# A change to a kernel

A Trainium2 kernel in raw Bass. Each change is traced through the code before it is run; then its result is given, and at the end why.

## The inputs

From the reference program:

~~~python
D_MODEL = 1024
BATCH = 1
SEQ = 256
DEPTH = 1
CHUNK = 64
Q_BLOCK = 128
SB_HEADS = 8
SB_HEAD_DIM = D_MODEL // SB_HEADS
SB_WIDTH = SB_HEADS * SB_HEAD_DIM
RET_HEADS = 4
RET_KEY_DIM = D_MODEL // RET_HEADS
RET_VAL_DIM = D_MODEL // RET_HEADS
RET_QK_WIDTH = RET_HEADS * RET_KEY_DIM
RET_WIDTH = RET_HEADS * RET_VAL_DIM
ROPE_BASE = 10000.0
EPS = 1e-6
SPLIT_SIZES = (SB_WIDTH, SB_WIDTH, SB_WIDTH, SB_WIDTH,
               RET_QK_WIDTH, RET_QK_WIDTH, RET_WIDTH, RET_WIDTH,
               D_MODEL, D_MODEL)
IN_COLS = sum(SPLIT_SIZES)
SPLIT_POINTS = tuple(int(v) for v in np.cumsum(SPLIT_SIZES)[:-1])
MLA_HEADS = 8
QK_NOPE = 64
QK_ROPE = 32
QK_HEAD = QK_NOPE + QK_ROPE
V_HEAD = 64
Q_LORA = 256
KV_LORA = 128
ROPE_THETA = 10000.0
RWKV_HEADS = 8
RWKV_HEAD = 64
RWKV_DIM = RWKV_HEADS * RWKV_HEAD
DECAY_LORA = 64
AAA_LORA = 64
GATE_LORA = 128
GN_EPS = 64e-5
PEER_HEADS = 8
N_KEYS = 128
N_EXPERTS = N_KEYS * N_KEYS
D_KEY = 256
HALF_KEY = D_KEY // 2
TOPK = 16
def setup_inputs(seed=0):
    out = dict(first_inputs(seed))
    for name, value in second_inputs(seed + 1).items():
        if name != "x":
            out[name + "_2"] = value
    return out
def setup_inputs(seed=0):
    import zlib
    import numpy as np
    out = dict(_drawn_inputs(seed))
    spreads = {}
    factors = {'b_merge': 8.0,
     'sb_q_gain': 8.0,
     'sb_k_gain': 8.0,
     'ret_out_gain': 3.529,
     'norm_mix_2': 5.083,
     'q_a_norm_2': 64.0,
     'w_uq_2': 17.644,
     'kv_a_norm_2': 64.0,
     'q_norm_2': 64.0,
     'k_norm_2': 64.0,
     'w_decay_up_2': 64.0,
     'w_aaa_up_2': 3.545,
     'aaa_base_2': 5.002,
     'k_k_2': 64.0,
     'k_a_2': 7.525,
     'r_k_2': 4.091,
     'ln_x_w_2': 64.0,
     'ln_x_b_2': 200.0,
     'norm_ffn_2': 39.168,
     'w_ukv_2': 5.022,
     'w_o_mla_2': 4.987,
     'decay_base_2': 8.0,
     'w_query_2': 8.0,
     'sub_keys1_2': 8.0,
     'sub_keys2_2': 8.0,
     'expert_down_2': 8.0,
     'expert_up_2': 8.0}
    for name, (base, spread) in spreads.items():
        noise = np.random.default_rng([zlib.crc32(name.encode()), seed]).standard_normal(out[name].shape)
        drawn = base * np.exp(spread * noise) if base else spread * noise
        out[name] = __import__('jax').numpy.asarray(drawn.astype(out[name].dtype))
    for name, factor in factors.items():
        out[name] = (out[name] * factor).astype(out[name].dtype)
    return out
~~~

## The kernel

This version passes the check below. Parts that the changes do not touch are left out, as marked.

~~~python
from contextlib import ExitStack
import numpy as np
import concourse.bass as bass
from concourse import mybir
from concourse.alu_op_type import AluOpType as ALU
F32 = mybir.dt.float32
I32 = mybir.dt.int32
U32 = mybir.dt.uint32
F32R = mybir.dt.float32r
ACT = mybir.ActivationFunctionType
AX = mybir.AxisListType.X
P = 128
S = 256
TT = S // P
# ... lines 15 to 22 left out
RH, RN = 8, 64
RD = RH * RN
# ... lines 25 to 30 left out
HALF = [slice(0, 64), slice(64, 128)]
T01, T1 = slice(0, 2 * P), slice(2 * P, 3 * P)
def constants():
# ... lines 34 to 51 left out
    first = {k: np.asarray(v, np.float32) for k, v in c.items()}
    w = np.arange(RN)[None, :]
    sl = s % RN
    rate = -np.exp(-0.5)
    same = s // RN == t // RN
    c = {"upto": rate * ((s <= t) & same), "below": rate * ((s < t) & same),
         "ends": rate * np.stack([r // RN == 0, r // RN == 1], 1),
# ... lines 59 to 69 left out
    return first, second
def pack(tables):
    at, where = 0, {}
# ... lines 73 to 78 left out
        self.used, self.at = [0] * 8, {}
    def use(self, key, b):
        assert key not in self.at, key
        self.at[key] = (b, self.used[b])
# ... lines 83 to 94 left out
def program(nc, ctx, I, out):
# ... lines 96 to 138 left out
    shifted, lora_in, ones_set = sem("shifted"), sem("lora_in"), sem("ones_set")
    kk_raw, kk_squared, kk_summed, kk_rooted = (
        sem("kk_raw"), sem("kk_squared"), sem("kk_summed"), sem("kk_rooted"))
    kk_ready, bonus_raw, bonus_ready = sem("kk_ready"), sem("bonus_raw"), sem("bonus_ready")
    decay_up, keys_decayed = sem("decay_up"), sem("keys_decayed")
    chains_ready = sem("chains_ready")
    gates2_ready, blocks_masked, level_masked = sem("gates2_ready"), sem("blocks_masked"), sem("level_masked")
# ... lines 146 to 164 left out
    def fill(key, b):
        b, n = psum.use(key, b)
        if n:
            pe.wait_ge(free[b], n)
        return bank[b]
    def filled(key):
        return full[psum.at[key][0]]
    def emptied(key):
        return free[psum.at[key][0]]
    def held(eng, key):
        b, n = psum.at[key]
        eng.wait_ge(full[b], n + 1)
        return bank[b]
    def clear(eng, key):
        b, n = psum.at[key]
        eng.wait_ge(free[b], n + 1)
    side_next, block_next = [0], [0]
    def side(key):
        side_next[0] += 1
        return fill(key, 4 + (side_next[0] - 1) % 4)
# ... lines 185 to 200 left out
    def table(name):
        src, where = (I["first"], I["first_at"]) if name in I["first_at"] else (I["second"], I["second_at"])
        at, n = where[name]
# ... lines 204 to 234 left out
    def tiles_of(x):
        return [x[:, t, k * P:(k + 1) * P] for t in range(TT) for k in range(x.shape[2] // P)]
# ... lines 237 to 285 left out
    strict, incl, id64, a0 = (carve(n, RN) for n in ("strict", "incl", "id64", "a0"))
    levels = carve("levels", 6 * RN)
# ... lines 288 to 327 left out
    RW = carve("RW", TT, 3 * RD + 256)
    beta, kappa = carve("beta", TT, RD), carve("kappa", TT, RD)
    arT = carve("arT", 4, 2, S)
    betaT, kappaT = carve("betaT", 4, S), carve("kappaT", 4, S)
# ... lines 332 to 335 left out
    sg, a_, kk, kx = (carve(n, TT, RD) for n in ("sg", "a", "kk", "kx"))
# ... lines 337 to 339 left out
    states = carve("states", 4, 4, RN)
    U = hT_flat[:, TT * RD:].rearrange("p (t n) -> p t n", t=TT)
    r_, k_, v_ = (RW[:, :, j * RD:(j + 1) * RD] for j in range(3))
    y = P2[:, :, MLA_IN:MLA_IN + RD]
    g_ = P2[:, :, MLA_IN + RD:MLA_IN + 2 * RD]
    NM = P2[:, :, MLA_IN + 2 * RD:MLA_IN + 3 * RD]
    rho = NM
    NMv = NM.rearrange("p t (h n) -> p t h n", h=RH)
    vh = v_.rearrange("p t (h n) -> p t h n", h=RH)
    cursor[0] = temps
    AT, BT, D1, D2, XI, YI, T1_ = (carve(n, TT, RH, RN) for n in ("AT", "BT", "D1", "D2", "XI", "YI", "T1_"))
# ... lines 351 to 353 left out
    odds = [range(q, RH, 2) for q in range(2)]
    ks, bonus, ys = stat[:, 64:80], stat[:, 80:96], stat[:, 96:112]
    ksv, ysv, bonus_h = (x.rearrange("p (t h) -> p t h", t=TT) for x in (ks, ys, bonus))
# ... lines 357 to 360 left out
    def by_head(x):
        return x.rearrange("p t (h d) -> p t h d", h=RH)
    def each(x):
        return x.unsqueeze(3).broadcast_to([P, TT, RH, RN])
    def mask(x, n=RH):
        return x.unsqueeze(1).broadcast_to([P, n, RN])
    def chunk(t, cp):
        return slice((2 * t + cp) * RN, (2 * t + cp + 1) * RN)
# ... lines 369 to 388 left out
    for j, at in enumerate((4 * 4 * D, 5 * 4 * D, 0, 4 * D)):
# ... lines 390 to 400 left out
    HALVES, PAIRS = 4, 2
    cursor[0] = gelu_at + 4 * KEPT * S
    iota, tokens = carve("iota_keys", P), carve("tokens", TT)
    keys, keysT = carve("keys", 2, P), carve("keysT", 2, P)
    qT, sc = carve("qT", 2 * PEER_H, S), carve("sc", TH, 2, N_KEYS)
    peer_tmp = carve("peer_tmp", TT, D)
    s_now, s_rest = carve("s_now", HALVES, N_KEYS), carve("s_rest", HALVES, N_KEYS)
    best, which = carve("best", HALVES, TOPK), carve("which", HALVES, TOPK, dt=U32)
    cand, cand_rest = carve("cand", PAIRS, TOPK, TOPK), carve("cand_rest", PAIRS, TOPK * TOPK)
    best_sum, which_sum = carve("best_sum", PAIRS, TOPK), carve("which_sum", PAIRS, TOPK, dt=U32)
    TP = TT * PAIRS
    top_v, top_at = carve("top_v", TP, TOPK), carve("top_at", TP, TOPK, dt=U32)
    top_key = carve("top_key", TP, 2, TOPK, dt=U32)
    gate_norm = carve("gate_norm", TP)
    rank_u, rank = carve("rank_u", 2, TP, TOPK, dt=U32), carve("rank", 2, TP, TOPK)
    key_of, sel_key = carve("key_of", 2, TP, TOPK), carve("sel_key", 2, TP, TOPK)
# ... lines 417 to 424 stand in the diff
    def pe_turn(tag, tiles, size=4):
        for k in range(len(tiles) // size):
            pe_turn_bank(tag, tiles, k, size)
    def pe_features(tag, tmp, base, t):
        pe.wait_ge(normed, base + t + 1)
        for k in range(0, KT, 4):
            b = fill((tag, t, k // 4), 4 + 2 * t + k // 4)
            for n in range(4):
                m = pe.transpose(b[:, n * P:(n + 1) * P], tmp[:, t, (k + n) * P:(k + n + 1) * P], ident)
            m.then_inc(filled((tag, t, k // 4)), 1)
    def pe_sums(key, lhs, w, t, aside=None):
        b = block_next[0]
        block_next[0] = (b + 1) % 4
        sums = fill(key, b)[:, 0:w.shape[2]]
        for k in range(w.shape[1]):
            if aside and k == 5:
# ... lines 441 to 444 left out
    def pe_three(o, lhs, lhs_high, rhs, rhs_high, start, stop):
        pe.matmul(o, lhsT=lhs_high.bitcast(F32R), rhs=rhs_high.bitcast(F32R), start=start, stop=False,
                  skip_group_check=True)
        pe.matmul(o, lhsT=lhs_high.bitcast(F32R), rhs=rhs.bitcast(F32R), start=False, stop=False,
                  skip_group_check=True)
        return pe.matmul(o, lhsT=lhs.bitcast(F32R), rhs=rhs_high.bitcast(F32R), start=False, stop=stop,
                         skip_group_check=True)
    def pe_halves(name, hi, lo, t, halves):
        i = chunk_at[name]
        key = (*name, 0, t)
        if key not in psum.at:
            b = block_next[0]
            block_next[0] = (b + 1) % 4
            fill(key, b)
        sums = bank[psum.at[key][0]]
        for half in halves:
            h = 2 * i + half
            pe.wait_ge(w_low_made, h)
            for k in range(KT // 2):
                at = (slice(None), half * KT // 2 + k, slice(t * P, (t + 1) * P))
# ... lines 465 to 478 left out
    def pe_first_half():
        pe.wait_ge(half_in[0], 16)
        for t in range(TT):
            b = block_next[0]
            block_next[0] = (b + 1) % 4
            sums = fill(("in", 0, 0, t), b)
            for k in (0, 1):
                clear(pe, ("h1", t, k))
            for k in range(KT // 2):
                m = pe.matmul(sums, lhsT=h_raw[t][:, k, :], rhs=half_view(0)[:, k, :], start=(k == 0), stop=False,
                              skip_group_check=True)
        m.then_inc(half_done, 1)
    def pe_ada_row(r, b):
        row = fill(("ada", r), b)[0:1, :]
# ... lines 493 to 498 left out
    def pe_sb_turn(i, j):
        b = fill(("sbT", i, j), 4 + j)
# ... lines 501 to 505 left out
    def pe_sb_score(i, j):
        z, q, k = fill(("sbz", i, j), 6 + j), sb_T[j][:, 0, :], sb_T[j][:, 1, :]
        clear(pe, ("sbT", i, j))
        pe.matmul(z[:, T01], lhsT=k[:, 0:P], rhs=q, start=True, stop=False, skip_group_check=True)
        pe.matmul(z[:, T1], lhsT=k[:, P:], rhs=q[:, P:], start=False, stop=False,
                  skip_group_check=True).then_inc(filled(("sbz", i, j)), 1)
    def pe_sb_keep(i, j):
        z = fill(("sbk", i, j), 6 + j)
        pe.matmul(z[:, T01], lhsT=negtri, rhs=sb_p[j][:, T01], start=False, stop=False, skip_group_check=True)
        pe.matmul(z[:, P:2 * P], lhsT=negones, rhs=sb_p[j][:, T1], start=False, stop=False, skip_group_check=True)
        pe.matmul(z[:, T1], lhsT=negtri, rhs=sb_p[j][:, T1], start=False, stop=True,
                  skip_group_check=True).then_inc(filled(("sbk", i, j)), 1)
    def pe_sb_weigh(i, j):
        o, w = fill(("sbo", i, j), 6 + j), sb_w[j]
# ... lines 520 to 524 left out
    def pe_ret_turn(i, j):
        pe.wait_ge(ret_rotated, 2 * i + j + 1)
        for qk in range(2):
            b = fill(("retT", i, j, qk), 4 + 2 * j + qk)
# ... lines 529 to 532 left out
    def pe_ret_score(i, j):
        z, q, k = fill(("retz", i, j), 4 + 2 * j), ret_T[j][:, 0], ret_T[j][:, 1]
        clear(pe, ("retT", i, j, 1))
        for h in range(2):
            pe.matmul(z[:, T01], lhsT=k[:, h, 0:P], rhs=q[:, h, :], start=(h == 0), stop=False, skip_group_check=True)
            m = pe.matmul(z[:, T1], lhsT=k[:, h, P:], rhs=q[:, h, P:], start=False, stop=(h == 1), skip_group_check=True)
        m.then_inc(filled(("retz", i, j)), 1)
    def pe_ret_weigh(i, j):
        o, w = fill(("reto", i, j), 5 + 2 * j), ret_w[j]
# ... lines 542 to 546 left out
    def pe_first_block():
# ... lines 548 to 551 left out
        for x in range(40):
# ... lines 553 to 564 left out
            if x == 39:
                for j in range(2):
                    clear(pe, ("sbo", 3, j))
                pe_turn("oaT", tiles_of(P1[:, :, G_, :]))
# ... lines 569 to 577 left out
    def pe_merge():
        b = side(("modT",))
        pe.wait_ge(mod_in, 64)
        pe.transpose(b[:, 0:48], mod_rows[0:48, :], ident[0:48, 0:48]).then_inc(filled(("modT",)), 1)
        for c in range(2):
            for t in range(TT):
# ... lines 584 to 586 left out
                if c and t:
                    pe_halves(("sb", 1), oa_hi, oa_lo, 1, (0,))
                    pe.wait_ge(ret_done, 1)
                    pe_turn("obT", tiles_of(ret_o))
# ... lines 591 to 593 left out
        for c in range(2):
            for t in range(TT):
# ... lines 596 to 598 left out
                if c and t:
                    for k, n in ((0, 1), (2, 2)):
                        pe.wait_ge(merged_half, n)
                        pe_turn_bank("mT", tiles_of(merged1), k)
                    pe_halves(("ret", 1), h_hi, h_lo, 1, (0,))
                    pe.wait_ge(merged_half, 3)
                    pe_turn_bank("mT", tiles_of(merged1), 1)
# ... lines 606 to 612 left out
        pe_turn_bank("mT", tiles_of(merged1), 3)
# ... lines 614 to 619 left out
    def pe_mla_turn(i, j):
        b = fill(("mlaT", i, j), 4 + j)
# ... lines 622 to 626 left out
    def pe_mla_score(i, j):
        z, T = fill(("mlaz", i, j), 4 + j), mla_T[j][0:QH].rearrange("p a n -> p (a n)")
# ... lines 629 to 631 left out
    def pe_mla_keys(i, j):
        b = fill(("mlak", i, j), 4 + j)
# ... lines 634 to 637 left out
    def pe_mla_weigh(i, j):
        o, w = fill(("mlao", i, j), 4 + j), mla_s[j]
# ... lines 640 to 643 left out
    def pe_mla():
# ... lines 645 to 651 left out
        pe_turn("latT", tiles_of(lat), size=3)
# ... lines 653 to 679 left out
        pe_turn("omT", tiles_of(om))
    def pe_rwkv():
        for j, n in ((3, 256), (1, CW), (0, CW), (2, CW)):
            for t in range(TT):
                clear(pe, ("rw", j, 0, t))
                b = side(("shift", j, t))
                at = slice(MLA_IN + j * CW, MLA_IN + j * CW + n)
# ... lines 687 to 692 left out
        for t in range(TT):
            b, x = side(("ldT", t)), RW[:, t, 3 * RD:]
# ... lines 695 to 698 left out
        for w in range(2):
            for t in range(TT):
                if w == 0:
                    clear(pe, ("ldT", t))
                tok = slice(t * P, (t + 1) * P)
                pe.matmul(side(("low", t, w)), lhsT=ldT[0:65, w, tok], rhs=lora[0:65, w, :], start=True,
                          stop=True).then_inc(filled(("low", t, w)), 1)
        for t in range(TT):
            clear(pe, ("low", t, 0))
            pe.matmul(side(("upto", t)), lhsT=upto, rhs=sg[:, t, :], start=True,
                      stop=True).then_inc(filled(("upto", t)), 1)
            pe.matmul(side(("below", t)), lhsT=below, rhs=sg[:, t, :], start=True,
                      stop=True).then_inc(filled(("below", t)), 1)
        b = side(("gend",))
        for p in range(4):
            for t in range(TT):
                m = pe.matmul(b[:, 4 * p + 2 * t:4 * p + 2 * t + 2], lhsT=sg[:, t, p * P:(p + 1) * P], rhs=ends,
                              start=True, stop=True)
        m.then_inc(filled(("gend",)), 1)
        for t in range(TT):
            pe.matmul(side(("gateup", t)), lhsT=gdT[:, t * P:(t + 1) * P], rhs=w_gate, start=True,
                      stop=True).then_inc(filled(("gateup", t)), 1)
        for n, (tag, x) in enumerate((("alphaT", alpha), ("rhoT", rho), ("kappaT", kappa), ("betaT", beta))):
# ... lines 722 to 728 stand in the diff
            pe_pairs("ab", betaT, t, (2 * t, 2 * t + 1))
            for q in range(2):
                b = fill(("xi", t, q), 4 + 2 * t + q)
                for h in odds[q]:
                    for cp in range(2):
                        m = pe.matmul(b[HALF[cp], h // 2 * RN:(h // 2 + 1) * RN],
                                      lhsT=arT[HALF[q], h // 2, 0, chunk(t, cp)],
                                      rhs=betaT[HALF[q], h // 2, chunk(t, cp)], start=True, stop=True)
# ... lines 737 to 743 stand in the diff
            for h in odds[q]:
                for cp in range(2):
                    o = b[HALF[cp], h // 2 * P:h // 2 * P + P].rearrange("p (a n) -> p a n", a=2)
# ... lines 747 to 779 stand in the diff
        side_next[0] = 0
        for t in range(TT):
            b = side(("bv", t))
            for h in range(RH):
                for rows in HALF:
                    m = pe.matmul(b[rows, h * RN:(h + 1) * RN], lhsT=BT[rows, t, h, :], rhs=vh[rows, t, h, :],
                                  start=True, stop=True)
            m.then_inc(filled(("bv", t)), 1)
            for cp in range(2):
                b = side(("w", t, cp))
                for h in range(RH):
                    m = pe.matmul(b[HALF[h % 2], h // 2 * RN:(h // 2 + 1) * RN],
                                  lhsT=alpha[HALF[cp], t, h * RN:(h + 1) * RN], rhs=YI[HALF[cp], t, h, :],
                                  start=True, stop=True)
                m.then_inc(filled(("w", t, cp)), 1)
            b = side(("u0", t))
            clear(pe, ("bv", t))
            for h in range(RH):
                for rows in HALF:
                    m = pe.matmul(b[rows, h * RN:(h + 1) * RN], lhsT=YI[rows, t, h, :], rhs=T1_[rows, t, h, :],
                                  start=True, stop=True)
            m.then_inc(filled(("u0", t)), 1)
        for t in range(TT):
            for cp in range(2):
                clear(pe, ("w", t, cp))
        for c in range(4):
            t, rows = c // 2, HALF[c % 2]
            for q in range(2):
                b = side(("ws", c, q))
                pe.wait_ge(state_ready, c + 1)
                for h in odds[q]:
                    m = pe.matmul(b[rows, h // 2 * RN:(h // 2 + 1) * RN], lhsT=WT[HALF[q], h // 2, chunk(t, c % 2)],
                                  rhs=states[HALF[q], c, h // 2, :], start=True, stop=True)
                m.then_inc(filled(("ws", c, q)), 1)
# ... lines 814 to 845 stand in the diff
        for part in range(2):
            for t in range(TT):
                pe_block(("o_mla",), omT, t, part, 2)
        pe.wait_ge(y_done, 1)
        pe_turn("yT", tiles_of(y))
        for k in range(2):
            clear(pe, ("yT", k))
        for part in range(2):
            for t in range(TT):
                pe_block(("o_rwkv",), yT, t, part, 2)
        pe.wait_ge(merged_half, 8)
        pe_turn("m2T", tiles_of(merged2))
        for k in range(4):
            clear(pe, ("m2T", k))
        pe_block(("out2", 0), hT, 0)
        pe_block(("out2", 1), hT, 0)
# ... lines 862 to 864 left out
    def pe_query():
# ... lines 866 to 869 left out
        b = fill(("keysT",), 4)
# ... lines 871 to 882 left out
    def pe_query_tokens(half, aside=None):
        name = ("query", 0)
        w, tok = chunk_view(name), slice(half * P, (half + 1) * P)
# ... lines 886 to 889 left out
        sums = fill((*name, 0, half), b)
# ... lines 891 to 898 left out
    def pe_query_whole(c, aside):
# ... lines 900 to 902 left out
        for t in range(2):
            b = block_next[0]
            block_next[0] = (b + 1) % 4
            sums = fill((*name, 0, t), b).rearrange("p (a n) -> p a n", a=2)
# ... lines 907 to 914 left out
    def pe_query_split(c):
        name = ("query", c)
        lo, hi = q_low[c - 2], q_high[c - 2]
        for half in range(2):
# ... lines 919 to 921 left out
            for t in range(2):
                if half == 0:
                    b = block_next[0]
                    block_next[0] = (b + 1) % 4
                    fill((*name, 0, t), b)
                sums = bank[psum.at[(*name, 0, t)][0]].rearrange("p (a n) -> p a n", a=2)
                for k2 in range(2):
                    for k in range(4 * half, 4 * half + 4):
                        at = (slice(None), k, slice((2 * t + k2) * P, (2 * t + k2 + 1) * P))
# ... lines 931 to 938 left out
    def pe_score(c, t):
# ... lines 940 to 946 left out
        b = side(("score", c, t))
# ... lines 948 to 953 left out
    def pe_tile_turn(n):
        pe.wait_ge(down_in[n % 3], 16 * (n // 3 + 1))
        for k4 in range(2):
            b = fill(("turn", n, k4), turn_banks[n % 3][k4])
# ... lines 958 to 960 left out
    def pe_tile_down(n):
        b = fill(("down", n), 6 + n % 2)[:, 0:S]
# ... lines 963 to 968 left out
    def pe_up_part(p, b):
        t, at = b // 2, slice(b % 2 * CW, (b % 2 + 1) * CW)
# ... lines 971 to 984 left out
    def pe_experts():
# ... lines 986 to 991 left out
        for b in range(4):
            fill(("acc", b), b)
# ... lines 994 to 1005 left out
    def v_turn(tag, dst, n, size=4):
        for k in range(0, n, 2):
            b = held(v, (tag, k))
            v.tensor_copy(dst(k * size, size), b[:, 0:size * P].rearrange("p (k n) -> p k n", k=size)
                          ).then_inc(emptied((tag, k)), 1)
    def by_tile(dst, n):
        return lambda k, c: dst[:, k % n:k % n + c, (k // n) * P:(k // n + 1) * P]
    def v_rstd(dst, sums, count):
        v.wait_ge(count[0], count[1])
        v_own.settle(v.reciprocal(dst, sums))
# ... lines 1016 to 1029 left out
    def v_take(key, dst):
        b = held(v, key)
        v.tensor_copy(dst, b[:, 0:dst.shape[1]]).then_inc(emptied(key), 1)
# ... lines 1033 to 1063 left out
    def v_high(dst, src):
        return v.tensor_copy(dst.bitcast(F32R), src)
    def v_low(dst, src, high):
        return v.tensor_tensor(dst.bitcast(F32R), src, high, ALU.subtract)
# ... lines 1068 to 1070 left out
    def v_turn_split(tag, hi, lo, n, banks=range(4)):
        for m, k in enumerate(banks):
            b = held(v, (tag, k))
            at = (slice(None), slice(k % 2 * 4, k % 2 * 4 + 4), slice(k // 2 * P, (k // 2 + 1) * P))
# ... lines 1075 to 1137 left out
    def v_first_block():
# ... lines 1139 to 1147 left out
        for t in range(TT):
            for k in range(2):
                v.wait_ge(h_rounded, 2 * t + k + 1)
                at = (slice(None), slice(4 * k, 4 * k + 4), slice(t * P, (t + 1) * P))
# ... lines 1152 to 1196 left out
    def v_gated(name, part, t, gate, to, merged, aside, count):
        at = slice(part * CW, (part + 1) * CW)
# ... lines 1199 to 1213 left out
    def v_merge():
# ... lines 1215 to 1259 left out
        for c in range(2):
            at = slice(c * CW, (c + 1) * CW)
# ... lines 1262 to 1304 left out
    def v_rope(dst, x, heads):
# ... lines 1306 to 1318 left out
        v.tensor_copy(dst[:, :, :, 0:R], p)
        v_own.settle(v.tensor_copy(dst[:, :, :, R:], q))
# ... lines 1321 to 1329 left out
    def v_mla_score(i, j):
# ... lines 1331 to 1333 left out
        for t, at in enumerate((slice(0, P), slice(P, 3 * P))):
# ... lines 1335 to 1346 left out
    def v_mla():
# ... lines 1348 to 1355 left out
        v_turn("latT", by_tile(latT, 3), 2, 3)
# ... lines 1357 to 1375 left out
        for dst, src, f, x, n, at in ((qh, Qv, 0, q_gain[:, 0:NOPE], NOPE, 0), (qh, Qv, 1, q_gain[:, NOPE:], ROPE, NOPE),
                                      (kh, KVv, 2, k_gain[:, 0:NOPE], NOPE, 0)):
            d = dst[:, :, :, at:at + n]
# ... lines 1379 to 1407 left out
        v_turn("omT", by_tile(omT, 4), 2)
    def v_rwkv():
# ... lines 1410 to 1414 left out
        for j, n in ((3, 256), (1, CW), (0, CW), (2, CW)):
            for t in range(TT):
                b = held(v, ("shift", j, t))
                v.tensor_tensor(RW[:, t, j * CW:j * CW + n], b[:, 0:n], mu[:, j * CW:j * CW + n],
                                ALU.mult).then_inc(emptied(("shift", j, t)), 1)
            if j == 0:
                v.wait_ge(shifted, 4)
                v.tensor_tensor(kk, k_, both(vec["k_k_2"]), ALU.mult).then_inc(kk_raw, 1)
        for t in range(TT):
            b = held(v, ("ldT", t))
            v.tensor_copy(ldT[0:64, :, t * P:(t + 1) * P], b[0:64, 0:2 * P].rearrange("p (w n) -> p w n", w=2))
            v.tensor_copy(gdT[:, t * P:(t + 1) * P], b[:, 2 * P:3 * P]).then_inc(emptied(("ldT", t)), 1)
        v.wait_ge(kk_squared, 1)
        v.tensor_reduce(ksv, by_head(alpha), AX, ALU.add).then_inc(kk_summed, 1)
        v.wait_ge(kk_rooted, 1)
        v_own.settle(v.tensor_scalar(ks, ks, 1e-12, None, ALU.max))
        v_own.settle(v.reciprocal(ks, ks))
        v.tensor_tensor(by_head(kk), by_head(kk), each(ksv), ALU.mult).then_inc(kk_ready, 1)
        for t in range(TT):
# ... lines 1434 to 1439 stand in the diff
        v.tensor_tensor(alpha, alpha, kk, ALU.mult).then_inc(chains_ready, 1)
        v.wait_ge(decay_up, 2)
        v.tensor_tensor(rho, rho, r_, ALU.mult).then_inc(chains_ready, 1)
        for t in range(TT):
            clear(v, ("upto", t))
# ... lines 1445 to 1454 stand in the diff
            for q in range(2):
                o = held(v, ("ab", t, q)).rearrange("p (h a n) -> p h a n", h=4, a=2)
                m = v.tensor_tensor(AT[:, t, q:RH:2, :], o[:, :, 0, :], mask(strict, 4), ALU.mult)
            v_own.settle(m)
            for q in range(2):
                b = held(v, ("xi", t, q))
                v.tensor_tensor(XI[:, t, q:RH:2, :], b[:, 0:4 * RN].rearrange("p (h n) -> p h n", h=4),
                                mask(a0, 4), ALU.mult).then_inc(emptied(("xi", t, q)), 1)
            v_own.settle(v.tensor_tensor(YI[:, t], AT[:, t], mask(levels[:, 0:RN]), ALU.mult))
            clear(v, ("xi", t, 1))
# ... lines 1465 to 1471 stand in the diff
    def v_kb(t):
        for q in range(2):
            o = held(v, ("kb", t, q)).rearrange("p (h a n) -> p h a n", h=4, a=2)
            v.tensor_tensor(BT[:, t, q:RH:2, :], o[:, :, 0, :], mask(strict, 4), ALU.mult)
# ... lines 1476 to 1483 stand in the diff
                                ALU.mult).then_inc(level_masked, 1)
            if i == 1:
                v_kb(1)
            if i == 2:
                v.wait_ge(bonus_raw, 1)
                v.tensor_tensor(y, y, both(vec["r_k_2"]), ALU.mult).then_inc(bonus_raw, 1)
            if i == 3:
                v.wait_ge(bonus_raw, 2)
                v.tensor_reduce(bonus_h, by_head(y), AX, ALU.add).then_inc(bonus_ready, 1)
            for t in range(TT):
                for tag, dst in (("x", XI), ("y", YI))[i // 4:]:
# ... lines 1495 to 1500 stand in the diff
                b = held(v, ("w", t, cp))
                v.tensor_copy(WT[:, :, chunk(t, cp)], b[:, 0:4 * RN].rearrange("p (a n) -> p a n", a=4)
                              ).then_inc(emptied(("w", t, cp)), 1)
        v.memset(states[:, 0], 0.0).then_inc(state_ready, 1)
        clear(v, ("u0", 1))
        for c in range(4):
            t, rows = c // 2, HALF[c % 2]
            for q in range(2):
                b = held(v, ("ws", c, q))
                uq, u0q = (x[rows, t, :].rearrange("p (h n) -> p h n", h=RH)[:, q:RH:2, :] for x in (U, u0))
                v.tensor_tensor(uq, u0q, b[rows, 0:4 * RN].rearrange("p (h n) -> p h n", h=4),
                                ALU.subtract).then_inc(emptied(("ws", c, q)), 1)
            if c == 3:
                break
            b = held(v, ("s", c))
            v.tensor_tensor(states[:, c + 1], b[:, 0:4 * RN].rearrange("p (a n) -> p a n", a=4), states[:, c],
                            ALU.add).then_inc(emptied(("s", c)), 1)
            clear(v, ("s", c))
            v.tensor_tensor(states[:, c + 1], states[:, c + 1], Gend[:, :, c:c + 1].broadcast_to([P, 4, RN]),
                            ALU.mult).then_inc(state_ready, 1)
            v.wait_ge(state_ready, c + 2)
        for t in range(TT):
            clear(v, ("yd", t))
            for q in range(2):
                b = held(v, ("ys", t, q))
                yq = by_head(y)[:, t, q:RH:2, :]
                v.tensor_tensor(yq, yq, b[:, 0:4 * RN].rearrange("p (h n) -> p h n", h=4),
                                ALU.add).then_inc(emptied(("ys", t, q)), 1)
        for q in range(2):
            clear(v, ("ys", 1, q))
    def v_mix():
        v_own.settle(v.tensor_reduce(ysv, by_head(y), AX, ALU.add))
        v_own.settle(v.tensor_scalar(ys, ys, -1.0 / RN, None, ALU.mult))
# ... lines 1534 to 1536 left out
        v_rstd(ys, ys, (y_rooted, 1))
# ... lines 1538 to 1541 left out
        v_own.settle(v.tensor_tensor(y, y, v_, ALU.add))
        v.tensor_tensor(y, y, g_, ALU.mult).then_inc(y_done, 1)
        v_turn("yT", by_tile(yT, 4), 2)
# ... lines 1545 to 1551 left out
        v_turn("m2T", by_tile(hT, KT), 4)
        v.wait_ge(gt_in, 16)
        for c in range(2):
            at = slice(c * CW, (c + 1) * CW)
# ... lines 1556 to 1560 left out
        for c in range(2):
            at = slice(c * CW, (c + 1) * CW)
# ... lines 1563 to 1574 left out
    def v_query_low(t):
        tok = slice(t * P, (t + 1) * P)
# ... lines 1577 to 1585 left out
    def v_query_split(n):
        w, at = chunk_view(("query", 2 + n // 2)), slice(4 * (n % 2), 4 * (n % 2) + 4)
# ... lines 1588 to 1602 left out
    def v_top(c, t, part):
# ... lines 1604 to 1620 left out
        else:
            v_eight(range(PAIRS), cand_rest, best_sum, 8)
            v_places(range(PAIRS), best_sum, which_sum, cand_rest)
            rows = slice(PAIRS * t, PAIRS * (t + 1))
# ... lines 1625 to 1634 left out
    def v_picks(c, part, ts=range(TT)):
        n, rows = PAIRS * len(ts), slice(PAIRS * ts.start, PAIRS * ts.stop)
# ... lines 1637 to 1654 left out
        else:
            v_own.settle(v.scalar_tensor_tensor(rank[:, 0, rows], sel_key[:, 0, rows], float(N_KEYS), sel_key[:, 1, rows],
                                                ALU.mult, ALU.add))
            for t in ts:
                own = slice(PAIRS * t, PAIRS * (t + 1))
# ... lines 1660 to 1665 left out
    def v_tile_turn(n):
        for k4 in range(2):
            key, at = ("turn", n, k4), slice(4 * k4, 4 * k4 + 4)
# ... lines 1669 to 1710 left out
    def v_experts():
# ... lines 1712 to 1722 left out
        for t in range(TT):
            for half in range(2):
                at = slice(half * CW, (half + 1) * CW)
# ... lines 1726 to 1728 left out
    v_first_block()
    v_merge()
    v_mla()
    v_rwkv()
    v_invert()
    v_states()
    v_mix()
    v_query()
    v_choose()
    v_experts()
    def a_load(dst, src, count):
        a.dma_start(dst, src, allow_slow_non_contiguous=True).then_inc(count, 16)
    def a_take(key, dst):
        b = held(a, key)
        a.copy(dst, b[:, 0:dst.shape[1]]).then_inc(emptied(key), 1)
    def a_turn(tag, dst, n, size=4):
        for k in range(1, n, 2):
# ... lines 1746 to 1751 stand in the diff
        a.activation(tmp[:, t, :], X[:, t, :], ACT.Square, accum_out=stat[:, t:t + 1]).then_inc(squared, 1)
        a.wait_ge(squared, base + t + 1)
        a_root(stat[:, 2 + t:3 + t], stat[:, t:t + 1], D, 1, rooted)
    def a_ada_store(x):
        if x in row_at:
            r = row_at[x]
            clear(a, ("ada", r))
            a.dma_start(mod_dram[:, mod_at[r]:mod_at[r] + CW], ada_b[r % 2][0:1, :]).then_inc(mod_out[r % 2], 16)
    def a_first_loads():
        for name, ap in (("negtri", negtri), ("negones", negones), ("lt", lt), ("ltbias", ltbias)):
            a_load(ap, table(name), first_in)
        for name, ap in (("cos", cos1), ("sin", sin1)):
            a_load(ap, table(name).rearrange("p (t n) -> p t n", t=TT), first_in)
        a_load(decay, table("decay").rearrange("p (h n) -> p h n", h=RET_H), first_in)
        a_load(sbgain[:, 0:1], I["sb_q_gain"].rearrange("a p -> p a"), first_in)
        a_load(sbgain[:, 1:2], I["sb_k_gain"].rearrange("a p -> p a"), first_in)
# ... lines 1768 to 1780 left out
        for n, (at, g) in enumerate(((0, 0), (16, 3))):
# ... lines 1782 to 1797 left out
    def a_ret_turn(i, j):
        b = held(a, ("retT", i, j, 1))
        a.copy(ret_T[j][:, 1, :, :], b.rearrange("p (h n) -> p h n", h=2)).then_inc(emptied(("retT", i, j, 1)), 1)
    def a_ret_weigh(i, j):
        o = held(a, ("reto", i, j))
        h = 2 * i + j
        a.copy(P1[:, :, RQ, h * RET_D:(h + 1) * RET_D], o.rearrange("p (t d) -> p t d", t=TT)
               ).then_inc(emptied(("reto", i, j)), 1)
    def a_split(h):
# ... lines 1807 to 1810 left out
        a.copy(w_hi[w_high_at[h]].bitcast(F32R), half_view(h)).then_inc(w_high, 1)
    def a_turn_split(tag, hi, banks=range(4)):
        for k in banks:
            b = held(a, (tag, k))
            at = (slice(None), slice(k % 2 * 4, k % 2 * 4 + 4), slice(k // 2 * P, (k // 2 + 1) * P))
            a.copy(hi[at].bitcast(F32R), b.rearrange("p (k n) -> p k n", k=4)).then_inc(turn_high, 1)
    def a_first_block():
# ... lines 1818 to 1822 left out
        for t in range(TT):
            for k in range(2):
                clear(a, ("h1", t, k))
                at = (slice(None), slice(4 * k, 4 * k + 4), slice(t * P, (t + 1) * P))
                a.copy(h_hi[at].bitcast(F32R), h_raw[t][:, 4 * k:4 * k + 4, :]).then_inc(h_rounded, 1)
# ... lines 1828 to 1936 left out
    def a_mla_turn(i, j):
        if j % 2 == 0:
            b = held(a, ("mlaT", i, j))
            a.copy(mla_T[j][0:QH].rearrange("p a n -> p (a n)"), b[0:QH, :]).then_inc(emptied(("mlaT", i, j)), 1)
    def a_mla_score(i, j):
        for t, at in enumerate((slice(0, P), slice(P, 3 * P))):
# ... lines 1943 to 1945 left out
    def a_mla_keys(i, j):
        if j % 2:
            b = held(a, ("mlak", i, j))
            a.copy(mla_s[j], b[:, 0:3 * P]).then_inc(emptied(("mlak", i, j)), 1)
    def a_mla():
# ... lines 1951 to 1960 left out
        a_turn("latT", by_tile(latT, 3), 2, 3)
# ... lines 1962 to 1987 left out
        a_turn("omT", by_tile(omT, 4), 2)
    def a_rwkv():
        a.wait_ge(shifted, 2)
        a.activation(RW[:, :, 3 * RD:3 * RD + 64], RW[:, :, 3 * RD:3 * RD + 64], ACT.Tanh)
        a.activation(RW[:, :, 3 * RD + 128:], RW[:, :, 3 * RD + 128:], ACT.Sigmoid).then_inc(lora_in, 1)
        a.wait_ge(kk_raw, 1)
        a.activation(alpha, kk, ACT.Square).then_inc(kk_squared, 1)
        a.wait_ge(kk_summed, 1)
        a.activation(ks, ks, ACT.Sqrt).then_inc(kk_rooted, 1)
        for w, dst in ((0, sg), (1, a_)):
            for t in range(TT):
                b = held(a, ("low", t, w))
                a.activation(dst[:, t, :], b, ACT.Sigmoid).then_inc(emptied(("low", t, w)), 1)
        a.wait_ge(shifted, 8)
        for t in range(TT):
            b = held(a, ("upto", t))
            a.activation(rho[:, t, :], b, ACT.Exp).then_inc(decay_up, 1)
            a.activation(beta[:, t, :], b, ACT.Exp, scale=-1.0).then_inc(emptied(("upto", t)), 1)
            b = held(a, ("below", t))
            a.activation(alpha[:, t, :], b, ACT.Exp).then_inc(emptied(("below", t)), 1)
        b = held(a, ("gend",))
# ... lines 2009 to 2016 stand in the diff
        for t in range(TT):
            x = P2[:, t, GATES:]
            a.activation(x, x, ACT.Sigmoid).then_inc(gates2_ready, 1)
    def a_states():
        for i in range(5):
            for t in range(TT):
                a_take(("n", i, t), T1_[:, t].rearrange("p h n -> p (h n)"))
        for t in range(TT):
            a_take(("bv", t), T1_[:, t].rearrange("p h n -> p (h n)"))
            b = held(a, ("u0", t))
            a.mul(u0[:, t, :], b, -1.0).then_inc(emptied(("u0", t)), 1)
        a.wait_ge(bonus_ready, 1)
        for t in range(TT):
            a_take(("yd", t), y[:, t, :])
    def a_mix():
        a.wait_ge(late_out, 16 * 4)
# ... lines 2033 to 2036 left out
        a_root(ys, ys, RN, 2, y_rooted)
        a_turn("yT", by_tile(yT, 4), 2)
# ... lines 2039 to 2043 left out
        a_turn("m2T", by_tile(hT, KT), 4)
# ... lines 2045 to 2049 left out
    def a_query_features(t):
        tok = slice(t * P, (t + 1) * P)
# ... lines 2052 to 2058 left out
        a.copy(hT_high[:, :, tok].bitcast(F32R), h_query[:, :, tok]).then_inc(h_high_ready, 1)
    def a_query_split(n):
        at = slice(4 * (n % 2), 4 * (n % 2) + 4)
        a.wait_ge(half_in[n], 16 * (SPLIT // 2 + 1))
        a.copy(q_high[n // 2][:, at, :].bitcast(F32R), chunk_view(("query", 2 + n // 2))[:, at, :]).then_inc(w_high, 1)
    def a_query_copy(c, t):
        b = held(a, ("query", c, 0, t))
        if c:
            a.copy(qT[:, 4 * c + 2 * t:4 * c + 2 * t + 2, :], b.rearrange("p (a n) -> p a n", a=2)
                   ).then_inc(emptied(("query", c, 0, t)), 1)
        else:
            a.copy(qT[:, 0:4, t * P:(t + 1) * P], b.rearrange("p (a n) -> p a n", a=4)).then_inc(emptied(("query", 0, 0, t)), 1)
    def a_score_copy(c, t):
        b = held(a, ("score", c, t))
        a.copy(sc[:, 4 * c + 2 * t:4 * c + 2 * t + 2], b.rearrange("p (h a n) -> p h a n", h=2, a=2)
# ... lines 2074 to 2110 left out
    def a_tile_turn(n):
        if n > 2:
            held(a, ("down", n - 3))
        for k4 in range(2):
            key, at = ("turn", n, k4), slice(4 * k4, 4 * k4 + 4)
            b = held(a, key).rearrange("p (k n) -> p k n", k=4)
            a.copy(dT_high[n % 3][:, at, :].bitcast(F32R), b).then_inc(down_high, 1)
# ... lines 2118 to 2120 left out
    def a_split_up(p):
# ... lines 2122 to 2126 left out
        a.copy(up_hi[p % 4].bitcast(F32R), up_tile[p % 4]).then_inc(up_high, 1)
    def a_weigh(p):
# ... lines 2129 to 2131 left out
        a.copy(A_high[p % 4].bitcast(F32R), G[:, p, :]).then_inc(a_high_made, 1)
# ... lines 2133 to 2183 left out
    def g_rwkv():
        g.wait_ge(x_added, 2)
        g.wait_ge(third_in, 16 * 7)
        for j, n in ((3, 256), (1, CW), (0, CW), (2, CW)):
            for t in range(TT):
                clear(g, ("shift", j, t))
                x = RW[:, t, j * CW:j * CW + n]
                g.tensor_tensor(x, x, P2[:, t, MLA_IN + j * CW:MLA_IN + j * CW + n], ALU.add).then_inc(shifted, 1)
# ... lines 2192 to 2194 left out
        g.tensor_tensor(by_head(v_), by_head(v_), each(bonus_h), ALU.mult).then_inc(bonus_v, 1)
# ... lines 2196 to 2232 left out
    def s_halves():
        for h in range(2 * SPLIT):
# ... lines 2235 to 2237 left out
            rows = slice(h % 2 * D // 2, (h % 2 + 1) * D // 2)
# ... lines 2239 to 2249 left out
    def s_chunks():
        for i, (name, w, c0, n) in enumerate(chunks):
# ... lines 2252 to 2263 left out
            if name in (("query", 2), ("query", 3)):
                for half in range(2):
                    rows, n = slice(half * D // 2, (half + 1) * D // 2), 2 * (name[1] - 2) + half
# ... lines 2267 to 2288 left out
    def s_experts():
# ... lines 2290 to 2311 left out
        for t in range(TT):
            for half in range(2):
                at = slice(half * CW, (half + 1) * CW)
# ... lines 2315 to 2321 left out
def kernel(**inputs):
# ... lines 2323 to 2325 left out
    arrays, I = {}, {}
    def give(name, a):
        arrays[f"in_{name}_dram"] = a
        I[name] = nc.dram_tensor(f"in_{name}_dram", a.shape, mybir.dt.from_np(a.dtype), kind="ExternalInput").ap()
    for name in inputs:
        give(name, np.ascontiguousarray(inputs[name]))
    for name, tables in zip(("first", "second"), constants()):
# ... lines 2333 to 2339 left out
~~~

## The check

Each version is built for the chip and then run in the instruction-level simulator with its race detector on. The run must end, and the outputs must be finite and agree with the reference within bounds. A version can fail by a data race, a semaphore race, a deadlock, NaN or inf, wrong values, a read of memory that it has not written, or a refusal by the build. The simulator fills memory that was never written with NaN and refuses most reads of bytes that still belong to an earlier tile.

## Change 1, to the kernel above

~~~diff
--- before.py
+++ after.py
@@ -417,8 +417,8 @@
     eq = [carve(f"eq{x}", TP, TOPK, TOPK) for x in range(2)]
     cursor[0] = gelu_at
     X_back, gt_back, scaled = carve("X_back", TT, D), carve("gt_back", D), carve("scaled", TT, D)
-    def pe_turn_bank(tag, tiles, k, size=4):
-        b = fill((tag, k), 4 + k % 4)
+    def pe_turn_bank(tag, tiles, k, size=4, first=0):
+        b = fill((tag, k), 4 + (first + k) % 4)
         for n in range(size):
             m = pe.transpose(b[:, n * P:(n + 1) * P], tiles[k * size + n], ident)
         m.then_inc(filled((tag, k)), 1)
@@ -722,7 +722,8 @@
             pe.wait_ge(chains_ready, (1, 2, 2, 3)[n])
             if tag == "kappaT":
                 pe.wait_ge(keys_decayed, 1)
-            pe_turn(tag, tiles_of(x))
+            for k in range(2):
+                pe_turn_bank(tag, tiles_of(x), k, first=2 * (n % 2))
         for t in range(TT):
             for tag in ("alphaT", "rhoT", "betaT"):
                 clear(pe, (tag, t))
@@ -737,7 +738,6 @@
                 m.then_inc(filled(("xi", t, q)), 1)
         for t in range(TT):
             clear(pe, ("kappaT", t))
-        pe_pairs("kb", kappaT, 0, (6, 7))
     def pe_pairs(tag, src, t, banks):
         for q in range(2):
             b = fill((tag, t, q), banks[q])
@@ -747,33 +747,41 @@
                     m = pe.matmul(o, lhsT=src[HALF[q], h // 2, chunk(t, cp)],
                                   rhs=arT[HALF[q], h // 2, :, chunk(t, cp)], start=True, stop=True)
             m.then_inc(filled((tag, t, q)), 1)
+    def pe_level_n(i, t):
+        b = fill(("n", i, t), 4 + t)
+        pe.wait_ge(level_masked, 2 * i + t + 1)
+        if i:
+            clear(pe, ("x", i - 1, t))
+            clear(pe, ("y", i - 1, t))
+        for h in range(RH):
+            for rows in HALF:
+                m = pe.matmul(b[rows, h * RN:(h + 1) * RN], lhsT=NMv[rows, t, h, :],
+                              rhs=XI[rows, t, h, :], start=True, stop=True)
+        m.then_inc(filled(("n", i, t)), 1)
+    def pe_level_xy(i, t):
+        bx, by = fill(("x", i, t), 2 * t) if i < 4 else None, fill(("y", i, t), 2 * t + 1)
+        clear(pe, ("n", i, t))
+        for h in range(RH):
+            for rows in HALF:
+                at = slice(h * RN, (h + 1) * RN)
+                if i < 4:
+                    mx = pe.matmul(bx[rows, at], lhsT=YI[rows, t, h, :], rhs=T1_[rows, t, h, :], start=True, stop=True)
+                my = pe.matmul(by[rows, at], lhsT=T1_[rows, t, h, :], rhs=YI[rows, t, h, :], start=True, stop=True)
+        if i < 4:
+            mx.then_inc(filled(("x", i, t)), 1)
+        my.then_inc(filled(("y", i, t)), 1)
     def pe_invert():
-        for i in range(5):
-            for t in range(TT):
-                b = fill(("n", i, t), 4 + t)
-                pe.wait_ge(level_masked, 2 * i + t + 1)
-                if i:
-                    clear(pe, ("x", i - 1, t))
-                    clear(pe, ("y", i - 1, t))
-                for h in range(RH):
-                    for rows in HALF:
-                        m = pe.matmul(b[rows, h * RN:(h + 1) * RN], lhsT=NMv[rows, t, h, :],
-                                      rhs=XI[rows, t, h, :], start=True, stop=True)
-                m.then_inc(filled(("n", i, t)), 1)
-            if i == 0:
-                pe_pairs("kb", kappaT, 1, (6, 7))
-            for t in range(TT):
-                bx, by = fill(("x", i, t), t) if i < 4 else None, fill(("y", i, t), 2 + t)
-                clear(pe, ("n", i, t))
-                for h in range(RH):
-                    for rows in HALF:
-                        at = slice(h * RN, (h + 1) * RN)
-                        if i < 4:
-                            mx = pe.matmul(bx[rows, at], lhsT=YI[rows, t, h, :], rhs=T1_[rows, t, h, :], start=True, stop=True)
-                        my = pe.matmul(by[rows, at], lhsT=T1_[rows, t, h, :], rhs=YI[rows, t, h, :], start=True, stop=True)
-                if i < 4:
-                    mx.then_inc(filled(("x", i, t)), 1)
-                my.then_inc(filled(("y", i, t)), 1)
+        pe_level_n(0, 0)
+        pe_level_xy(0, 0)
+        pe_level_n(0, 1)
+        pe_pairs("kb", kappaT, 0, (6, 7))
+        pe_level_xy(0, 1)
+        pe_pairs("kb", kappaT, 1, (6, 7))
+        for i in range(1, 5):
+            for t in range(TT):
+                pe_level_n(i, t)
+            for t in range(TT):
+                pe_level_xy(i, t)
         for t in range(TT):
             clear(pe, ("y", 4, t))
     def pe_states():
@@ -814,32 +822,42 @@
             if c == 3:
                 break
             b = side(("s", c))
+            o = [b[HALF[h % 2], h // 2 * RN:(h // 2 + 1) * RN] for h in range(RH)]
+            at = [slice(h * RN, (h + 1) * RN) for h in range(RH)]
+            for h in range(RH):
+                pe.matmul(o[h], lhsT=kappa[rows, t, at[h]], rhs=v_[rows, t, at[h]], start=(h < 2), stop=False,
+                          skip_group_check=True)
             for q in range(2):
                 clear(pe, ("ws", c, q))
             for h in range(RH):
-                o = b[HALF[h % 2], h // 2 * RN:(h // 2 + 1) * RN]
-                at = slice(h * RN, (h + 1) * RN)
-                pe.matmul(o, lhsT=kappa[rows, t, at], rhs=v_[rows, t, at], start=True, stop=False)
-                m = pe.matmul(o, lhsT=beta[rows, t, at], rhs=U[rows, t, at], start=False, stop=True)
+                m = pe.matmul(o[h], lhsT=beta[rows, t, at[h]], rhs=U[rows, t, at[h]], start=False, stop=(h > 5),
+                              skip_group_check=True)
             m.then_inc(filled(("s", c)), 1)
+            if c == 1:
+                pe_inner(0)
+            if c == 2:
+                pe_outer(0)
         for q in range(2):
             clear(pe, ("ws", 3, q))
-        for t in range(TT):
-            b = side(("yd", t))
-            for h in range(RH):
-                for rows in HALF:
-                    at = slice(h * RN, (h + 1) * RN)
-                    pe.matmul(b[rows, at], lhsT=D1[rows, t, h, :], rhs=U[rows, t, at], start=True, stop=False)
-                    m = pe.matmul(b[rows, at], lhsT=D2[rows, t, h, :], rhs=v_[rows, t, at], start=False, stop=True)
-            m.then_inc(filled(("yd", t)), 1)
-            for q in range(2):
-                b = side(("ys", t, q))
-                for h in odds[q]:
-                    for cp in range(2):
-                        m = pe.matmul(b[HALF[cp], h // 2 * RN:(h // 2 + 1) * RN],
-                                      lhsT=arT[HALF[q], h // 2, 1, chunk(t, cp)],
-                                      rhs=states[HALF[q], 2 * t + cp, h // 2, :], start=True, stop=True)
-                m.then_inc(filled(("ys", t, q)), 1)
+        pe_inner(1)
+        pe_outer(1)
+    def pe_inner(t):
+        b = side(("yd", t))
+        for h in range(RH):
+            for rows in HALF:
+                at = slice(h * RN, (h + 1) * RN)
+                pe.matmul(b[rows, at], lhsT=D1[rows, t, h, :], rhs=U[rows, t, at], start=True, stop=False)
+                m = pe.matmul(b[rows, at], lhsT=D2[rows, t, h, :], rhs=v_[rows, t, at], start=False, stop=True)
+        m.then_inc(filled(("yd", t)), 1)
+    def pe_outer(t):
+        for q in range(2):
+            b = side(("ys", t, q))
+            for h in odds[q]:
+                for cp in range(2):
+                    m = pe.matmul(b[HALF[cp], h // 2 * RN:(h // 2 + 1) * RN],
+                                  lhsT=arT[HALF[q], h // 2, 1, chunk(t, cp)],
+                                  rhs=states[HALF[q], 2 * t + cp, h // 2, :], start=True, stop=True)
+            m.then_inc(filled(("ys", t, q)), 1)
     def pe_mix():
         for k in range(2):
             clear(pe, ("omT", k))
@@ -1434,6 +1452,8 @@
             clear(v, ("low", t, 1))
         v_own.settle(v.scalar_tensor_tensor(kx, a_, -1.0, both(vec["k_a_2"]), ALU.add, ALU.mult))
         v_own.settle(v.scalar_tensor_tensor(kx, kx, 1.0, k_, ALU.add, ALU.mult))
+        v.wait_ge(shifted, 8)
+        v.tensor_tensor(y, r_, kx, ALU.mult).then_inc(bonus_raw, 1)
         for t in range(TT):
             clear(v, ("below", t))
         v.wait_ge(kk_ready, 1)
@@ -1445,10 +1465,7 @@
         v.tensor_tensor(kappa, kx, beta, ALU.mult).then_inc(keys_decayed, 1)
         v_own.settle(v.tensor_tensor(a_, a_, kk, ALU.mult))
         v.tensor_tensor(beta, beta, a_, ALU.mult).then_inc(chains_ready, 1)
-        for tag, dst in (("alphaT", arT[:, :, 0, :]), ("rhoT", arT[:, :, 1, :]), ("kappaT", kappaT), ("betaT", betaT)):
-            v_turn(tag, by_tile(dst, 4), 2)
-            if tag == "rhoT":
-                v.tensor_tensor(y, r_, kx, ALU.mult).then_inc(bonus_raw, 1)
+        v_turn("betaT", by_tile(betaT, 4), 2)
         v_ada_row(11)
         clear(v, ("betaT", 1))
         for t in range(TT):
@@ -1465,7 +1482,6 @@
             v.tensor_tensor(XI[:, t], XI[:, t], mask(id64), ALU.add)
             v.tensor_tensor(NMv[:, t], AT[:, t], mask(levels[:, RN:2 * RN]), ALU.mult).then_inc(level_masked, 1)
             v_own.settle(v.tensor_tensor(YI[:, t], YI[:, t], mask(id64), ALU.add))
-        for t in range(TT):
             for q in range(2):
                 o = held(v, ("ab", t, q)).rearrange("p (h a n) -> p h a n", h=4, a=2)
                 v.tensor_tensor(D1[:, t, q:RH:2, :], o[:, :, 1, :], mask(incl, 4), ALU.mult).then_inc(emptied(("ab", t, q)), 1)
@@ -1476,8 +1492,6 @@
             v.tensor_tensor(D2[:, t, q:RH:2, :], o[:, :, 1, :], mask(incl, 4), ALU.mult).then_inc(emptied(("kb", t, q)), 1)
     def v_invert():
         for i in range(5):
-            if i == 0:
-                v_kb(0)
             for t in range(TT if i else 0):
                 held(v, ("n", i - 1, t))
                 v.tensor_tensor(NMv[:, t], AT[:, t], mask(levels[:, (i + 1) * RN:(i + 2) * RN]),
@@ -1495,6 +1509,8 @@
                     b = held(v, (tag, i, t))
                     d = dst[:, t].rearrange("p h n -> p (h n)")
                     v.tensor_tensor(d, d, b, ALU.add).then_inc(emptied((tag, i, t)), 1)
+                if (i, t) == (0, 0):
+                    v_kb(0)
     def v_states():
         for t in range(TT):
             for cp in range(2):
@@ -1746,6 +1762,9 @@
             b = held(a, (tag, k))
             a.copy(dst(k * size, size), b[:, 0:size * P].rearrange("p (k n) -> p k n", k=size)
                    ).then_inc(emptied((tag, k)), 1)
+    def a_turn_one(tag, dst, k, size=4):
+        b = held(a, (tag, k))
+        a.copy(dst(k * size, size), b[:, 0:size * P].rearrange("p (k n) -> p k n", k=size)).then_inc(emptied((tag, k)), 1)
     def a_root(dst, sums, n, eps_col, count):
         a.activation(dst, sums, ACT.Sqrt, bias=col[:, eps_col:eps_col + 1], scale=1.0 / n).then_inc(count, 1)
     def a_squares(tmp, base, t):
@@ -2009,8 +2028,10 @@
         a.activation(Gend.rearrange("p a c -> p (a c)"), b[:, 0:16], ACT.Exp).then_inc(emptied(("gend",)), 1)
         for t in range(TT):
             a_take(("gateup", t), g_[:, t, :])
-        for tag, dst in (("alphaT", arT[:, :, 0, :]), ("rhoT", arT[:, :, 1, :]), ("kappaT", kappaT), ("betaT", betaT)):
-            a_turn(tag, by_tile(dst, 4), 2)
+        for tag, dst in (("alphaT", arT[:, :, 0, :]), ("rhoT", arT[:, :, 1, :]), ("kappaT", kappaT)):
+            for k in range(2):
+                a_turn_one(tag, by_tile(dst, 4), k)
+        a_turn("betaT", by_tile(betaT, 4), 2)
         for c in range(4):
             for t in range(TT):
                 clear(a, ("gate", c, 0, t))
~~~

### Trace

**Step 1. Inventory, in the diff's order.**
- `pe_turn_bank` gains `first=0`. The bank becomes `4 + (first + k) % 4`.
- `pe_rwkv`: the four chain transposes use `first=2 * (n % 2)`. This puts alphaT on 4,5, rhoT on 6,7, kappaT on 4,5 and betaT on 6,7. `pe_pairs("kb", kappaT, 0, (6, 7))` leaves the tail.
- `pe_invert` is split into `pe_level_n` (bank 4+t) and `pe_level_xy` (x on 2t, y on 2t+1; before, t and 2+t). Level 0 is interleaved with the two kb pairs.
- `pe_states`: the kappa·v matmuls are hoisted, start is h<2 and stop is h>5. `pe_inner(0)` follows s(1), `pe_outer(0)` follows s(2), and part 1 comes at the end.
- DVE: `y = r_*kx` is earlier, behind `shifted` 8; only betaT bank 0 is turned by DVE; D1 is written inside the t loop; `v_kb(0)` comes after x,y(0,0).
- ACT: `a_turn_one` takes both banks of alphaT, rhoT and kappaT; betaT is still split.

**Step 2. Transposes.** There are eight tiles of size 4, so k is 0 and 1. kappaT's fill on 4 and 5 waits for the frees of alphaT, and betaT's on 6 and 7 for the frees of rhoT. ACT drains alphaT 0,1, rhoT 0,1, kappaT 0,1, betaT 1; DVE drains betaT 0 through `range(0, n, 2)`. Every bank has one taker. The DVE increments that PE waits for (`chains_ready` 1, 2, 3 and `keys_decayed`) precede any DVE wait on a turned bank, so no cycle forms. `clear(pe, (tag, t))` covers alphaT, rhoT and betaT before ab and xi, and `clear(pe, ("kappaT", t))` stands before kb. Destinations are unchanged, since `dst(k * size, size)` is the same expression.

**Step 3. Is rho overwritten before its transpose ends?** `rho = NM`, and DVE writes NMv in the level loop. DVE no longer takes rhoT. It does wait for betaT 0 full and `clear(v, ("betaT", 1))`. Those fills on banks 6 and 7 waited for rhoT 0 and 1 to be freed, and ACT freed them only after the transposes were full. The chain orders both halves of rho ahead of NMv.

**Step 4. The early y.** y is P2 columns `MLA_IN:MLA_IN + RD`, the j=0 slice that the gpsimd adds read. Those adds are increments 5 and 6 of `shifted`; `v.wait_ge(shifted, 8)` covers all eight. The PE shift products were held by DVE earlier. r_ is complete with increment 6, and kx is settled just above. Beside `x_added` 2 and `third_in`, gpsimd's adds wait only for the shift banks, which DVE emptied before, so the wait ends. ACT's g_ and rho lie in other slices. `bonus_raw` is incremented to 1 here and to 2 at i=2, and both waits remain.

**Step 5. Does xy(0,0) read YI before the identity is added?** `level_masked` is incremented on the NMv write, and `YI += id64` follows it. The n(0,0) matmuls read NMv and XI only. Then `pe_level_xy(0, 0)` reads YI[:,0] with only `level_masked` 1 awaited, where formerly PE had passed 2 and the kb(1) fill. The new fills are on banks 0 and 1, whose last holders are ab(0,0) and ab(0,1). Those are emptied by the D1 writes, now placed after `v_own.settle` of YI for t=0. The fill therefore waits for YI. For t=1 the banks are 2 and 3, held by ab(1,0) and ab(1,1), again emptied after the YI[:,1] settle. The fills on the ab banks, which the D1 writes empty only after the YI settle, give this order.

**Step 6. Level 0 by hand.** PE does:
- n(0,0) on 4 (xi(0,0) freed), then x and y on 0 and 1 after ACT takes n(0,0);
- n(0,1) on 5 after `level_masked` 2, then kb(0) on 6,7 (xi(1,q) freed);
- xy(0,1) on 2,3, then kb(1), which waits for v_kb(0).

DVE adds x(0,0) and y(0,0), runs v_kb(0), adds x(0,1) and y(0,1), then does masks 3 and 4, then v_kb(1). kb(0) is issued before xy(0,1), and v_kb(0) needs nothing later. No cycle. At i=1, n(1,0) waits `level_masked` 3; at i=4, n(4,1) waits 10, and DVE gives two per level. At i=4 x is skipped on both sides (`[i // 4:]`).

NMv is rewritten only after `held(v, ("n", i - 1, t))`. T1_[:,t] is rewritten after n(i,t), which waited for x and y of i-1. The YI add waits for y full, and the y matmuls are the last readers.

**Step 7. Can D1[:,0] now hit live bytes?** It may be written while PE still reads betaT for t=1. The temps base is left out, but AT, XI and YI for t=0 were already written in that window, and old D1 writes ran beside kb's kappaT and arT reads. No printed line shows an overlap.

**Step 8. The s group and has_written.** h=0 starts on partitions 0-63 and h=1 on 64-127. By the Trainium skill's PSUM page, a start clears the whole bank on the quadrants written. So h=0 clears quadrants 0-1 and h=1 clears 2-3. Heads 2 to 7 find clear bits at their own columns and overwrite; the beta pass finds set bits and adds. No start comes between the passes. Under the former per-head start this split would have lost sums; the `start=(h < 2)` avoids that. DVE reads after the last matmul only.

**Step 9. Side banks in pe_states.** From 0: bv0 4, w 5,6, u0 7, and the same for t=1. Then:
- c=0: ws 4,5, s 6
- c=1: ws 7,4, s 5, yd0 6
- c=2: ws 7,4, s 5, ys(0,0) 6, ys(0,1) 7
- c=3: ws 4,5
- end: yd1 6, ys(1,0) 7, ys(1,1) 4

ys(0,0) waits for ACT's take of yd0. ACT waits u0 and `bonus_ready`, which DVE gives at i=3 of v_invert, earlier. ws(3,*) needs the frees of ws(2,1) and s(2), both from the DVE loop. yd1 needs ys(0,0) freed, which DVE does after ws(3,*), already issued. It closes without a cycle. The hoisted kappa matmuls go to bank 6, 5 or 5, never to a bank DVE is reading for ws.

**Step 10. Data of the moved parts.** inner(0) reads U of chunks 0 and 1; ws(0,q) and ws(1,q) were cleared by then. DVE next writes U[:,1], disjoint. outer(0) reads states 0 and 1, awaited through `state_ready` 3. inner(1) follows `clear(pe, ("ws", 3, q))`, and outer(1) reads states 2 and 3 under `state_ready` 4. ACT's y[:,0] write follows `bonus_ready`, hence the last read of y by the reduction. DVE adds ys after `clear(v, ("yd", t))`. The gpsimd rewrite of v_ has its waits left out; yd1 is still the last PE reader of v_ and still precedes ys(1,*).

**Step 11. Weighing.** No fault was met. The riskiest new access is the read of YI[:,0] in xy(0,0), closed by `fill(("x", i, t), 2 * t)` waiting on the ab banks that D1 empties after the YI settle. Next is the s accumulation, closed by `start=(h < 2)`. The remaining risk is unseen aliasing. The forecast is a pass.

Verdict before the run: it passes the check (chance of passing: 88 in 100).

### Result

The version passed the check. It also gave the right result on a Trainium2 chip.

## Why change 1 passed

A near version failed with a data race:

~~~text
RaceCondition: Single-core race (core 0)
READ(kx_174) without proper synchronization with prior op WRITE(D2_181) which is DVE instruction #557, but this READ is only synchronized with DVE instructions through #551.
Prior Instruction I-11868 : DVE TensorTensor out=[dt.float32@D2_181_set+512:[[1024, 128], [128, 4], [1, 64]]] in=[dt.float32@bank6_set+64:[[512, 128], [128, 4], [1, 64]], dt.float32@incl_111_set:[[64, 128], [0, 4], [1, 64]]] op=AluOpType.mult  update:S[bank6_free]++1
[cut]
~~~

From that version to this one:

~~~diff
--- before.py
+++ after.py
@@ -1453,4 +1453,6 @@
         v_own.settle(v.scalar_tensor_tensor(kx, a_, -1.0, both(vec["k_a_2"]), ALU.add, ALU.mult))
         v_own.settle(v.scalar_tensor_tensor(kx, kx, 1.0, k_, ALU.add, ALU.mult))
+        v.wait_ge(shifted, 8)
+        v.tensor_tensor(y, r_, kx, ALU.mult).then_inc(bonus_raw, 1)
         for t in range(TT):
             clear(v, ("below", t))
@@ -1497,5 +1499,4 @@
             if i == 1:
                 v_kb(1)
-                v.tensor_tensor(y, r_, kx, ALU.mult).then_inc(bonus_raw, 1)
             if i == 2:
                 v.wait_ge(bonus_raw, 1)
~~~

The weak place is the lifetime of `kx`. The message pairs READ(kx_174) with WRITE(D2_181), so the two share bytes; the temps base is left out. The product `v.tensor_tensor(y, r_, kx, ALU.mult)` must therefore be issued before `v_kb` writes `D2`.

This version does that. The product follows the settle of `kx`, behind `v.wait_ge(shifted, 8)`, which covers all eight gpsimd adds, including those into `r_` and those that read the slice `y` occupies. The last use of `kx` is then `kappa = kx * beta`, also before `v_kb(0)` and `v_kb(1)`. In the kernel before the change the product stood after the rhoT turn, again ahead of `v_kb`.

The near version had it after `v_kb(1)` at `i == 1`. The named write goes to `D2_181_set+512` from bank6 under `incl`, which is `v_kb(1)` with t=1, q=0. The read was synchronized only through DVE #551, the write is #557. By the Trainium skill's VectorE page, the DRAIN does not make a same-engine read-after-write safe. A wait would not restore the product: `D2` has replaced `kx` in the shared bytes, so values would likely be wrong (not run).

The trace in hindsight. The forecast was right. 

Steps 5, 8, 9 and 10 carried the pass, and their banks and counts recount correctly. Step 4 checked `y` and `r_` under `shifted` 8 and the settle of `kx`, but never asked which later write ends the life of `kx`. Step 7 asked about aliasing only for D1, closed with the temps base left out, and step 11 kept unseen aliasing as a remaining risk. The near version's message shows such an alias, `kx` with `D2`; the early product stays clear of it. The pass settles D1's earlier write for the simulator, and the chip run gave the right result.

To carry over. When a read of a temporary is moved, find the first later write to any buffer that may share its bytes and check that the read is still issued before it and that the write is ordered behind the read; a wait on that write cannot bring the old data back.
